# A change to a kernel

A Trainium2 kernel in Tile. Each change is traced through the code before it is run; then its result is given, and at the end why.

## The inputs

From the reference program:

~~~python
D_MODEL = 1024
BATCH = 1
SEQ = 1024
DEPTH = 1
MEM_LEN = 256
NORM_EPS = 1e-6
GDN_HEADS = 8
GDN_DK = 128
GDN_DV = 128
GDN_CONV = 4
GDN_CHUNK = 64
DIFF_HEADS = 8
DIFF_DH = 64
DIFF_Q_BLOCK = 128
MEM_HEADS = 4
MEM_DH = 256
N_BRANCH = 3
GDN_W = GDN_HEADS * GDN_DV
GDN_QKV_W = 2 * GDN_HEADS * GDN_DK + GDN_W
DIFF_W = DIFF_HEADS * 2 * DIFF_DH
MEM_W = MEM_HEADS * MEM_DH
IN_SPLITS = (GDN_QKV_W, GDN_HEADS, GDN_HEADS, GDN_W, DIFF_W, DIFF_W, DIFF_W, DIFF_W, MEM_W, MEM_W, N_BRANCH * D_MODEL)
IN_COLS = sum(IN_SPLITS)
kernel_name = "hybrid_gdn_diffattn_memxattn_gated_merge"
_drawn_inputs = setup_inputs
def setup_inputs(seed: int = 0) -> dict:
    key = jax.random.key(seed)
    ks = jax.random.split(key, 20)
    f32 = jnp.float32
    nrm = lambda k, shape, scale: jax.random.normal(k, shape, f32) * scale
    x = nrm(ks[0], (BATCH, SEQ, D_MODEL), 1.0)
    mem = nrm(ks[1], (BATCH, MEM_LEN, D_MODEL), 1.0)
    pre_norm_w = 1.0 + nrm(ks[2], (DEPTH, D_MODEL), 0.02)
    post_norm_w = 1.0 + nrm(ks[3], (DEPTH, D_MODEL), 0.02)
    w_in = nrm(ks[4], (DEPTH, D_MODEL, IN_COLS), D_MODEL ** -0.5)
    gdn_conv_w = nrm(ks[5], (DEPTH, GDN_CONV, GDN_QKV_W), GDN_CONV ** -0.5)
    gdn_a_log = jnp.log(jax.random.uniform(ks[6], (DEPTH, GDN_HEADS), f32, 1.0, 16.0))
    dt = jnp.exp(jax.random.uniform(ks[7], (DEPTH, GDN_HEADS), f32, math.log(1e-3), math.log(1e-1)))
    gdn_dt_bias = dt + jnp.log(-jnp.expm1(-dt))
    gdn_norm_w = 1.0 + nrm(ks[8], (DEPTH, GDN_DV), 0.02)
    diff_lambda = nrm(ks[9], (DEPTH, 4, DIFF_DH), 0.1)
    diff_norm_w = 1.0 + nrm(ks[10], (DEPTH, 2 * DIFF_DH), 0.02)
    mem_norm_w = 1.0 + nrm(ks[11], (DEPTH, D_MODEL), 0.02)
    w_mem_kv = nrm(ks[12], (DEPTH, D_MODEL, 2 * MEM_W), D_MODEL ** -0.5)
    w_br_gdn = nrm(ks[13], (DEPTH, GDN_W, D_MODEL), GDN_W ** -0.5)
    w_br_diff = nrm(ks[14], (DEPTH, DIFF_W, D_MODEL), DIFF_W ** -0.5)
    w_br_mem = nrm(ks[15], (DEPTH, MEM_W, D_MODEL), MEM_W ** -0.5)
    w_out = nrm(ks[16], (DEPTH, D_MODEL, D_MODEL), D_MODEL ** -0.5)
    return {"x": x, "mem": mem, "pre_norm_w": pre_norm_w, "post_norm_w": post_norm_w, "w_in": w_in, "gdn_conv_w": gdn_conv_w, "gdn_a_log": gdn_a_log, "gdn_dt_bias": gdn_dt_bias, "gdn_norm_w": gdn_norm_w, "diff_lambda": diff_lambda, "diff_norm_w": diff_norm_w, "mem_norm_w": mem_norm_w, "w_mem_kv": w_mem_kv, "w_br_gdn": w_br_gdn, "w_br_diff": w_br_diff, "w_br_mem": w_br_mem, "w_out": w_out}
def setup_inputs(seed=0):
    import zlib
    import numpy as np
    out = dict(_drawn_inputs(seed))
    spreads = {}
    factors = {'post_norm_w': 4.244,
     'gdn_norm_w': 4.863,
     'diff_lambda': 5.746,
     'diff_norm_w': 5.578,
     'mem_norm_w': 8.0}
    for name, (base, spread) in spreads.items():
        noise = np.random.default_rng([zlib.crc32(name.encode()), seed]).standard_normal(out[name].shape)
        drawn = base * np.exp(spread * noise) if base else spread * noise
        out[name] = __import__('jax').numpy.asarray(drawn.astype(out[name].dtype))
    for name, factor in factors.items():
        out[name] = (out[name] * factor).astype(out[name].dtype)
    return out
~~~

## The kernel

This version passes the check below.

~~~python
import math
from contextlib import ExitStack
import concourse.bass as bass
import concourse.tile as tile
from concourse import mybir
from concourse.masks import make_identity
from concourse._compat import with_exitstack
F32 = mybir.dt.float32
F32R = mybir.dt.float32r
AF = mybir.ActivationFunctionType
ALU = mybir.AluOpType
PSUM = bass.MemoryType.PSUM
DRAM = bass.MemoryType.DRAM
P = 128
S = 1024
D = 1024
KT = D // P
NT = S // P
H = 8
MEM = 256
EPS = 1e-6
NEG = -1.0e30
LAM_INIT = 0.8 - 0.6 * math.exp(-0.3 * 0)
C_QKV = 0
C_AB = 3072
C_Z = 3088
C_DQ = C_Z + 1024
C_DK = C_DQ + 1024
C_DV = C_DK + 1024
C_DZ = C_DV + 1024
C_MQ = C_DZ + 1024
C_MZ = C_MQ + 1024
C_G = C_MZ + 1024
def bc(ap, n):
    return ap.unsqueeze(2).to_broadcast([ap.shape[0], ap.shape[1], n])
def bm(ap, m):
    return ap.unsqueeze(1).to_broadcast([ap.shape[0], m, ap.shape[1]])
@with_exitstack
def hybrid_layer_kernel(
    ctx: ExitStack,
    tc: tile.TileContext,
    x, mem, pre_w, post_w, w_in, conv_w, a_log, dt_bias, gdn_w, lam_v, diff_w,
    mem_w, w_kv, w_bg, w_bd, w_bm, w_out, out,
):
    nc = tc.nc
    x, mem, w_in, conv_w, lam_v, w_kv, w_bg, w_bd, w_bm, w_out, out = (
        t[0] for t in (x, mem, w_in, conv_w, lam_v, w_kv, w_bg, w_bd, w_bm, w_out, out)
    )
    def pool(name, bufs=1, space=None):
        kw = {} if space is None else {"space": space}
        return tc.tile_pool(name=name, bufs=bufs, **kw)
    cp = ctx.enter_context(pool("const"))
    hp = ctx.enter_context(pool("hp"))
    yp = ctx.enter_context(pool("yp"))
    op = ctx.enter_context(pool("op"))
    wp = ctx.enter_context(pool("wp"))
    sm = ctx.enter_context(pool("sm"))
    dp = ctx.enter_context(pool("dp", space=DRAM))
    accp = ctx.enter_context(pool("accp", space=PSUM))
    uid = [0]
    def nm(s):
        uid[0] += 1
        return f"{s}_{uid[0]}"
    def ot(shape=(P, 8, P), dt=F32):
        return op.tile(list(shape), dt, name=nm("o"), tag="o", bufs=8)
    def qt(shape=(P, S), dt=F32):
        return op.tile(list(shape), dt, name=nm("q"), tag="q", bufs=8)
    def ht():
        return hp.tile([P, D], F32R, name=nm("h"), tag="h", bufs=16)
    def yt(shape=(P, S), dt=F32):
        return yp.tile(list(shape), dt, name=nm("y"), tag="y", bufs=8)
    def acc():
        return accp.tile([P, S], F32, name=nm("acc"), tag="acc", bufs=2)
    side = {}
    def side_banks(stack, n_sp, n_sc):
        side["pool"] = stack.enter_context(pool(nm("sidp"), space=PSUM))
        side["sp"], side["sc"] = n_sp, n_sc
    def sp():
        return side["pool"].tile([P, 4, P], F32, name=nm("sp"), tag="sp", bufs=side["sp"])
    def sc():
        return side["pool"].tile([P, 4, P], F32, name=nm("sc"), tag="sc", bufs=side["sc"])
    def small(shape, tag, bufs=2, dt=F32):
        return sm.tile(list(shape), dt, name=nm(tag), tag=tag, bufs=bufs)
    def cst(shape, name, dt=F32):
        return cp.tile(list(shape), dt, name=name, tag=name)
    V, A, G, T = nc.vector, nc.scalar, nc.gpsimd, nc.tensor
    first = ExitStack()
    side_banks(first, 1, 3)
    ident = cst([P, P], "ident")
    make_identity(nc, ident)
    tri = cst([P, P], "tri")
    G.memset(tri, 1.0)
    G.affine_select(tri, tri, pattern=[[1, P]], compare_op=ALU.is_ge, fill=0.0, base=0, channel_multiplier=-1)
    mneg = cst([P, P], "mneg")
    G.memset(mneg, 0.0)
    G.affine_select(mneg, mneg, pattern=[[1, P]], compare_op=ALU.is_ge, fill=NEG, base=0, channel_multiplier=-1)
    ones = cst([P, P], "ones")
    G.memset(ones, 1.0)
    mhalf = cst([P, 8], "mhalf")
    G.memset(mhalf, -0.5)
    phalf = cst([P, 8], "phalf")
    G.memset(phalf, 0.5)
    NR = 96 + 8 + 8 + 1 + 1
    rows = ot([NR, P])
    nc.sync.dma_start(rows[0:96, :], conv_w.rearrange("j (t p) -> (j t) p", p=P))
    nc.sync.dma_start(rows[96:104, :], pre_w.rearrange("o (t p) -> (o t) p", p=P))
    nc.sync.dma_start(rows[104:112, :], mem_w.rearrange("o (t p) -> (o t) p", p=P))
    nc.sync.dma_start(rows[112:113, :], gdn_w)
    nc.sync.dma_start(rows[113:114, :], diff_w)
    cols = cst([P, NR], "cols")
    pr = sp()
    T.transpose(pr[:, 0, :NR], rows, ident[:NR, :NR])
    V.tensor_copy(cols, pr[:, 0, :NR])
    prew = cols[:, 96:104]
    memw = cols[:, 104:112]
    gdnw = cols[:, 112:113]
    dfw = cst([P, 1], "dfw")
    V.tensor_scalar(dfw, cols[:, 113:114], 1.0 - LAM_INIT, None, op0=ALU.mult)
    def rpow(out_, in_, mul, add, half):
        t = small([P, 8], "rp", 4)
        n = in_.shape[-1]
        V.tensor_scalar(t[:, :n], in_, mul, add, op0=ALU.mult, op1=ALU.add)
        G.tensor_tensor(out_, t[:, :n], half[:, :n], op=ALU.pow)
    def wsplit(src):
        shape = list(src.shape)
        raw = wp.tile(shape, F32, name=nm("wr"), tag="wr", bufs=3)
        nc.sync.dma_start(raw, src)
        hi = wp.tile(shape, F32R, name=nm("wh"), tag="wh", bufs=2)
        A.copy(hi, raw)
        lo = wp.tile(shape, F32R, name=nm("wl"), tag="wl", bufs=2)
        V.tensor_tensor(lo, raw, hi.bitcast(F32), op=ALU.subtract)
        return hi, lo
    def wcols(w, j, col, ncol=P):
        return w[j * 512:(j + 1) * 512, col:col + ncol].rearrange("(k p) c -> p k c", p=P)
    side_work = []
    def tick():
        while side_work:
            try:
                next(side_work[0])
                return
            except StopIteration:
                side_work.pop(0)
    def flush():
        while side_work:
            tick()
    def gemm(w, col, hh, hl):
        ps = acc()
        for j in range(2):
            hi, lo = wsplit(wcols(w, j, col))
            for kk in range(4):
                k = 4 * j + kk
                for f in range(2):
                    sl = slice(f * 512, f * 512 + 512)
                    T.matmul(ps[:, sl], lhsT=hi[:, kk], rhs=hh[k][:, sl], start=(k == 0), stop=False)
                    T.matmul(ps[:, sl], lhsT=hi[:, kk], rhs=hl[k][:, sl], start=False, stop=False)
                for f in range(2):
                    sl = slice(f * 512, f * 512 + 512)
                    T.matmul(ps[:, sl], lhsT=lo[:, kk], rhs=hh[k][:, sl], start=False, stop=(k == 7))
                tick()
        return ps
    hh = [ht() for _ in range(KT)]
    hl = [ht() for _ in range(KT)]
    for g4 in range(2):
        xs = []
        for t4 in range(4):
            t = 4 * g4 + t4
            xt = ot((P, D))
            nc.sync.dma_start(xt, x[t * P:(t + 1) * P, :])
            junk = ot((P, D))
            ss = small([P, 1], "ss", 4)
            A.activation(junk, xt, AF.Square, accum_out=ss)
            rs = small([P, 1], "rs", 4)
            rpow(rs, ss, 1.0 / D, EPS, mhalf)
            V.tensor_scalar(xt, xt, rs, None, op0=ALU.mult)
            xs.append(xt)
        for k in range(KT):
            pt = sp()
            for t4 in range(4):
                T.transpose(pt[:, t4], xs[t4][:, k * P:(k + 1) * P], ident)
            sl = slice(g4 * 512, g4 * 512 + 512)
            pf = pt.rearrange("p a b -> p (a b)")
            A.activation(hh[k][:, sl], pf, AF.Copy, scale=prew[:, k:k + 1])
            V.scalar_tensor_tensor(hl[k][:, sl], pf, prew[:, k:k + 1], hh[k][:, sl].bitcast(F32),
                                   op0=ALU.mult, op1=ALU.subtract)
    def head_out(o, fac, wcol):
        G.tensor_tensor(o, o, bc(fac, P), op=ALU.mult)
        res = qt()
        for b in range(2):
            pt = sc()
            for c4 in range(4):
                T.transpose(pt[:, c4], o[:, 4 * b + c4], ident)
            A.activation(res[:, b * 512:(b + 1) * 512], pt.rearrange("p a b -> p (a b)"), AF.Copy, scale=wcol)
        return res
    yscr = dp.tile([KT, P, S], F32, name="yscr")
    yh, yl = [], []
    def branch(bi, os, zcol, w_b, xtile):
        oh, ol = [], []
        for n in range(KT):
            pz = gemm(w_in, zcol + n * P, hh, hl)
            sz = yt()
            A.activation(sz, pz, AF.Silu)
            V.tensor_tensor(sz, sz, os[n], op=ALU.mult)
            hi = qt((P, S), F32R)
            A.copy(hi, sz)
            lo = ot((P, S), F32R)
            V.tensor_tensor(lo, sz, hi.bitcast(F32), op=ALU.subtract)
            oh.append(hi)
            ol.append(lo)
        gts = {}
        def gate(n):
            pg = gemm(w_in, C_G + bi * D + n * P, hh, hl)
            gt = xtile()
            A.activation(gt, pg, AF.Sigmoid)
            gts[n] = gt
        ahead = 4 if bi == 2 else 1
        for n in range(ahead):
            gate(n)
        for n in range(KT):
            if n + ahead < KT:
                gate(n + ahead)
            if bi:
                yp_ = xtile()
                nc.sync.dma_start(yp_, yscr[n])
            pb = gemm(w_b, n * P, oh, ol)
            t = gts.pop(n)
            V.tensor_tensor(t, pb, t, op=ALU.mult)
            if bi:
                G.tensor_tensor(t, t, yp_, op=ALU.add)
            if bi < 2:
                nc.sync.dma_start(yscr[n], t)
            else:
                hi = yt(dt=F32R) if n < 4 else qt((P, S), F32R)
                A.copy(hi, t)
                lo = yt(dt=F32R) if n < 4 else ot((P, S), F32R)
                V.tensor_tensor(lo, t, hi.bitcast(F32), op=ALU.subtract)
                yh.append(hi)
                yl.append(lo)
    with ExitStack() as gx:
        gx.enter_context(first)
        gp = gx.enter_context(pool("gp"))
        def vtile(shape=(P, S), dt=F32):
            return gp.tile(list(shape), dt, name=nm("v"), tag="v", bufs=4)
        def et(shape=(P, 512), dt=F32):
            return gp.tile(list(shape), dt, name=nm("e"), tag="e", bufs=3)
        wab = et((P, KT, 2, 16), F32R)
        raw = et((P, KT, 16))
        nc.sync.dma_start(raw, w_in[:, C_AB:C_AB + 16].rearrange("(k p) c -> p k c", p=P))
        A.copy(wab[:, :, 0], raw)
        V.tensor_tensor(wab[:, :, 1], raw, wab[:, :, 0].bitcast(F32), op=ALU.subtract)
        pab = acc()
        for k in range(KT):
            for f in range(2):
                sl = slice(f * 512, f * 512 + 512)
                w2 = wab[:, k].rearrange("p a b -> p (a b)")
                T.matmul(pab[:32, sl], lhsT=w2, rhs=hh[k][:, sl], start=(k == 0), stop=False)
                T.matmul(pab[:32, sl], lhsT=w2, rhs=hl[k][:, sl], start=False, stop=(k == 7))
        abT = vtile((32, S))
        A.copy(abT, pab[:32])
        pt = sp()
        pv = pt.rearrange("p a b -> p (a b)")[:, :256].rearrange("p (c e) -> p c e", e=32)
        for c in range(NT):
            T.transpose(pv[:, c], abT[:, c * P:(c + 1) * P], ident[:32, :32])
        ab0 = et((P, NT, 16))
        A.copy(ab0, pv[:, :, 0:16])
        ab = gp.tile([P, NT, 16], F32, name="ab")
        V.tensor_tensor(ab, pv[:, :, 16:32], ab0, op=ALU.add)
        hdt = cst([P, 2, 8], "hdt")
        nc.sync.dma_start(hdt[:, 0], a_log.to_broadcast([P, 8]))
        nc.sync.dma_start(hdt[:, 1], dt_bias.to_broadcast([P, 8]))
        nea = cst([P, 8], "nea")
        A.activation(nea, hdt[:, 0], AF.Exp)
        V.tensor_scalar(nea, nea, -1.0, None, op0=ALU.mult)
        def hc(name):
            return gp.tile([P, 8, NT], F32, name=name)
        beta = hc("beta")
        scratch = et((P, 6, 8, NT))
        gg, xa, e, s, u, acc_s = (scratch[:, n] for n in range(6))
        aT = ab[:, :, 0:8].rearrange("p c h -> p h c")
        bT = ab[:, :, 8:16].rearrange("p c h -> p h c")
        A.activation(beta, bT, AF.Exp, scale=-1.0)
        V.tensor_scalar(beta, beta, 1.0, None, op0=ALU.add)
        V.reciprocal(beta, beta)
        V.tensor_tensor(xa, aT, bc(hdt[:, 1], NT), op=ALU.add)
        V.tensor_scalar(e, xa, -1.0, None, op0=ALU.mult)
        V.tensor_tensor(e, e, xa, op=ALU.min)
        A.activation(e, e, AF.Exp)
        V.tensor_scalar(u, e, 2.0, None, op0=ALU.add)
        V.reciprocal(u, u)
        V.tensor_tensor(s, e, u, op=ALU.mult)
        V.tensor_tensor(u, s, s, op=ALU.mult)
        V.tensor_scalar(acc_s, u, 1.0 / 19, 1.0 / 17, op0=ALU.mult, op1=ALU.add)
        for n in (15, 13, 11, 9, 7, 5, 3, 1):
            V.tensor_tensor(acc_s, acc_s, u, op=ALU.mult)
            V.tensor_scalar(acc_s, acc_s, 1.0 / n, None, op0=ALU.add)
        V.tensor_tensor(acc_s, acc_s, s, op=ALU.mult)
        V.tensor_scalar(xa, xa, 0.0, None, op0=ALU.max)
        V.tensor_scalar(acc_s, acc_s, 2.0, None, op0=ALU.mult)
        V.tensor_tensor(xa, xa, acc_s, op=ALU.add)
        V.tensor_tensor(gg, xa, bc(nea, NT), op=ALU.mult)
        gflat = gg.rearrange("p h c -> p (h c)")
        pg = sp()
        T.matmul(pg[:, 0, :64], lhsT=tri, rhs=gflat, start=True, stop=True)
        T.matmul(pg[:, 1, :64], lhsT=ones, rhs=gflat, start=True, stop=True)
        T.matmul(pg[:64, 2, :], lhsT=gflat, rhs=tri, start=True, stop=True)
        negG, negeG, eGl, eLG = (hc(n) for n in ("negG", "negeG", "eGl", "eLG"))
        f64 = lambda t: t.rearrange("p h c -> p (h c)")
        V.tensor_scalar(f64(negG), pg[:, 0, :64], -1.0, None, op0=ALU.mult)
        A.activation(f64(negeG), pg[:, 0, :64], AF.Exp)
        A.activation(f64(eGl), pg[:, 1, :64], AF.Exp)
        V.tensor_scalar(negeG, negeG, -1.0, None, op0=ALU.mult)
        V.tensor_tensor(f64(eLG), pg[:, 1, :64], f64(negG), op=ALU.add)
        A.activation(eLG, eLG, AF.Exp)
        gT = et((64, P))
        A.copy(gT, pg[:64, 2, :])
        gscr = dp.tile([64, P], F32, name="gscr")
        nc.sync.dma_start(gscr, gT)
        def conv_head(col, tile_):
            t = (col - C_QKV) // P
            ps = gemm(w_in, col, hh, hl)
            a = tile_((P, S))
            wj = lambda j: cols[:, j * 24 + t:j * 24 + t + 1]
            A.activation(a, ps, AF.Copy, scale=wj(3))
            for s_ in (1, 2, 3):
                V.scalar_tensor_tensor(a[:, s_:], ps[:, :S - s_], wj(3 - s_), a[:, s_:],
                                       op0=ALU.mult, op1=ALU.add)
            A.activation(a, a, AF.Silu)
            return a
        fj, nk, kf = hc("fj"), hc("nk"), hc("kf")
        lscr = [dp.tile([4, 4, 8, 32, 32], F32, name=nm("lscr")) for _ in range(2)]
        xscr = [dp.tile([2, 4, 4, 8, 32, 32], F32, name=nm("xscr")) for _ in range(2)]
        def transposed(src, b, ps):
            for c4 in range(4):
                c = 4 * b + c4
                T.transpose(ps[:, c4], src[:, c * P:(c + 1) * P], ident)
        def squares(src, ss):
            ps = sp()
            for f in range(2):
                sq = et()
                A.activation(sq, src[:, f * 512:f * 512 + 512], AF.Square)
                for c4 in range(4):
                    T.matmul(ps[:, 0, 4 * f + c4:4 * f + c4 + 1], lhsT=sq[:, c4 * P:(c4 + 1) * P], rhs=ones[:, 0:1],
                             start=True, stop=True)
            V.tensor_copy(ss, ps[:, 0, 0:8])
        def decay(h, gm):
            nc.sync.dma_start(gm, gscr[8 * h:8 * h + 8, :].rearrange("c i -> (c i)").partition_broadcast(P))
            G.tensor_tensor(gm, gm, bm(mneg, 8), op=ALU.add)
            for c in range(8):
                A.activation(gm[:, c], gm[:, c], AF.Exp, bias=negG[:, h, c:c + 1])
            G.tensor_tensor(gm, gm, bc(fj[:, h], P), op=ALU.mult)
        def chunk_products(dst, kT, rt, gm):
            for b in range(2):
                pl = sp()
                for c4 in range(4):
                    cs = slice((4 * b + c4) * P, (4 * b + c4 + 1) * P)
                    T.matmul(pl[:, c4], lhsT=kT[:, cs], rhs=rt[:, cs], start=True, stop=True)
                bs = slice(4 * b, 4 * b + 4)
                V.tensor_tensor(dst[:, bs], pl, gm[:, bs], op=ALU.mult)
        def key_conv(h):
            kT.append(conv_head(C_QKV + 1024 + h * P, yt))
        def key_norm(h):
            ssk = small([P, 8], "ssk")
            squares(kT[h], ssk)
            V.tensor_scalar(fj[:, h], ssk, EPS, None, op0=ALU.add)
            V.reciprocal(fj[:, h], fj[:, h])
            V.tensor_tensor(fj[:, h], fj[:, h], beta[:, h], op=ALU.mult)
            rpow(nk[:, h], ssk, 1.0, EPS, phalf)
            V.tensor_tensor(kf[:, h], fj[:, h], eLG[:, h], op=ALU.mult)
            LT.append(ot())
            decay(h, LT[h])
        def key_low(h):
            chunk_products(LT[h], kT[h], kT[h], LT[h])
            for b in range(4):
                sl = slice(32 * b, 32 * b + 32)
                nc.sync.dma_start(lscr[h // 4][b, h % 4].rearrange("c j i -> j c i"), LT[h][sl, :, sl])
        def inverses(g):
            nb = qt((P, 32, 32))
            xb = qt((P, 32, 32))
            nc.sync.dma_start(nb, lscr[g].rearrange("b h c j i -> (b h c) j i"))
            G.memset(xb, 0.0)
            G.memset(xb.rearrange("p i c -> p (i c)")[:, 0:1024:33], 1.0)
            tmp = et((P, 256))
            for j in range(31):
                m, n = 31 - j, j + 1
                tv = tmp[:, :m * n].rearrange("p (i c) -> p i c", c=n)
                V.tensor_tensor(tv, bc(nb[:, j, j + 1:32], n), bm(xb[:, j, 0:n], m), op=ALU.mult)
                V.tensor_tensor(xb[:, j + 1:32, 0:n], xb[:, j + 1:32, 0:n], tv, op=ALU.subtract)
                yield
            V.tensor_copy(nb.rearrange("p c i -> p i c"), xb)
            nc.sync.dma_start(xscr[g][0].rearrange("b h c j i -> (b h c) j i"), nb)
            nc.sync.dma_start(xscr[g][1].rearrange("b h c j i -> (b h c) j i"), xb)
        def combine(g, h4, LT):
            XT = qt((P, 8, P))
            Xd = et((P, 8, 64))
            G.memset(XT, 0.0)
            G.memset(Xd, 0.0)
            for b in range(4):
                sl = slice(32 * b, 32 * b + 32)
                nc.sync.dma_start(XT[sl, :, sl], xscr[g][0, b, h4].rearrange("c j i -> j c i"))
                if b < 3:
                    cs = slice(32 * (b % 2), 32 * (b % 2) + 32)
                    nc.sync.dma_start(Xd[sl, :, cs], xscr[g][1, b, h4].rearrange("c i j -> i c j"))
            W = et((P, 8, 32))
            pw = [sc(), sc()]
            vw = lambda p_, n: p_.rearrange("p a b -> p (a b)")[:, :8 * n].rearrange("p (c n) -> p c n", n=n)
            w0, w1 = vw(pw[0], 32), vw(pw[1], 32)
            for c in range(8):
                T.matmul(w0[32:64, c], lhsT=LT[0:32, c, 32:64], rhs=Xd[0:32, c, 0:32], start=True, stop=True)
                T.matmul(w1[96:128, c], lhsT=LT[64:96, c, 96:128], rhs=Xd[64:96, c, 0:32], start=True, stop=True)
            V.tensor_copy(W[32:64], w0[32:64])
            A.copy(W[96:128], w1[96:128])
            px = [sc(), sc()]
            x0, x1 = vw(px[0], 32), vw(px[1], 32)
            for c in range(8):
                T.matmul(x0[0:32, c], lhsT=W[32:64, c], rhs=XT[32:64, c, 32:64], start=True, stop=True)
                T.matmul(x0[32:64, c], lhsT=XT[32:64, c, 32:64], rhs=W[32:64, c], start=True, stop=True)
                T.matmul(x1[64:96, c], lhsT=W[96:128, c], rhs=XT[96:128, c, 96:128], start=True, stop=True)
            V.tensor_scalar(XT[0:32, :, 32:64], x0[0:32], -1.0, None, op0=ALU.mult)
            V.tensor_scalar(Xd[32:64, :, 0:32], x0[32:64], -1.0, None, op0=ALU.mult)
            A.activation(XT[64:96, :, 96:128], x1[64:96], AF.Copy, scale=-1.0)
            W2 = et((P, 8, 64))
            p2 = vw(sc(), 64)
            for c in range(8):
                T.matmul(p2[64:128, c], lhsT=LT[0:64, c, 64:128], rhs=Xd[0:64, c], start=True, stop=True)
            A.copy(W2[64:128], p2[64:128])
            p3 = vw(sc(), 64)
            for c in range(8):
                T.matmul(p3[0:64, c], lhsT=W2[64:128, c], rhs=XT[64:128, c, 64:128], start=True, stop=True)
            V.tensor_scalar(XT[0:64, :, 64:128], p3[0:64], -1.0, None, op0=ALU.mult)
            return XT
        def prepare(h, kT, vt, qT):
            v3 = vt.rearrange("p (c d) -> p c d", d=P)
            for b in range(2):
                pv_ = sp()
                transposed(vt, b, pv_)
                bs = slice(4 * b, 4 * b + 4)
                V.tensor_tensor(v3[:, bs], pv_, bc(nk[:, h, bs], P), op=ALU.mult)
            ssq = small([P, 8], "ssq", 4)
            squares(qT, ssq)
            AT = ot()
            decay(h, AT)
            chunk_products(AT, kT, qT, AT)
            for f in range(2):
                eg = et()
                nc.sync.dma_start(eg, gscr[8 * h + 4 * f:8 * h + 4 * f + 4, :].rearrange("c i -> (c i)").partition_broadcast(P))
                A.activation(eg, eg, AF.Exp)
                sl = slice(f * 512, f * 512 + 512)
                G.tensor_tensor(qT[:, sl], qT[:, sl], eg, op=ALU.mult)
            return v3, ssq, AT
        def scan_pair(h0, kTs, qTs, vts, ATs, XTs, ssos):
            St = [None, None]
            for c in range(8):
                cs = slice(c * P, (c + 1) * P)
                for n in range(2):
                    h, vt, Sn = h0 + n, vts[n], St[n]
                    pa = sc()
                    if c < 7:
                        T.transpose(pa[:, 1], kTs[n][:, cs], ident)
                    if c:
                        T.matmul(pa[:, 0], lhsT=kTs[n][:, cs], rhs=Sn, start=True, stop=True)
                        V.scalar_tensor_tensor(vt[:, c], pa[:, 0], negeG[:, h, c:c + 1], vt[:, c],
                                               op0=ALU.mult, op1=ALU.add)
                    if c < 7:
                        kd = small([P, P], "kd", 3)
                        A.activation(kd, pa[:, 1], AF.Copy, scale=kf[:, h, c:c + 1])
                    py = sc()
                    T.matmul(py[:, 0], lhsT=XTs[n][:, c], rhs=vt[:, c], start=True, stop=True)
                    yv = small([P, P], "yv", 3)
                    V.tensor_copy(yv, py[:, 0])
                    if c < 7:
                        T.matmul(py[:, 1], lhsT=kd, rhs=yv, start=True, stop=True)
                        So = small([P, P], f"St{n}", 2)
                        if c:
                            V.scalar_tensor_tensor(So, Sn, eGl[:, h, c:c + 1], py[:, 1], op0=ALU.mult, op1=ALU.add)
                        else:
                            V.tensor_copy(So, py[:, 1])
                        St[n] = So
                    po = sc()
                    if c:
                        T.matmul(po[:, 0], lhsT=qTs[n][:, cs], rhs=Sn, start=True, stop=False)
                    T.matmul(po[:, 0], lhsT=ATs[n][:, c], rhs=yv, start=(c == 0), stop=True)
                    A.copy(vt[:, c], po[:, 0])
                    A.activation(po[:, 0], po[:, 0], AF.Square, accum_out=ssos[n][:, c:c + 1])
        def gdn_out(vt, ssq, sso):
            V.tensor_scalar(ssq, ssq, P * EPS, P * EPS * EPS, op0=ALU.mult, op1=ALU.add)
            V.scalar_tensor_tensor(sso, sso, 1.0 / P, ssq, op0=ALU.mult, op1=ALU.add)
            G.tensor_tensor(sso, sso, mhalf, op=ALU.pow)
            return head_out(vt, sso, gdnw)
        kT, LT, XT, os, vs, qs, pre = [], [], [], [], [], [], []
        def val(h):
            vs.append(conv_head(C_QKV + 2048 + h * P, vtile))
        def qry(h):
            qs.append(conv_head(C_QKV + h * P, ot))
        def prep(h):
            pre.append(prepare(h, kT[h], vs[h], qs[h]))
        def scan(h0):
            sl = slice(h0, h0 + 2)
            ssos = [small([P, 8], "sso", 4) for _ in range(2)]
            scan_pair(h0, kT[sl], qs[sl], [t[0] for t in pre[sl]], [t[2] for t in pre[sl]], XT[sl], ssos)
            return ssos
        def outs(h0, ssos):
            for n in range(2):
                os.append(gdn_out(pre[h0 + n][0], pre[h0 + n][1], ssos[n]))
        for h in range(H + 2):
            if h < H:
                key_conv(h)
            else:
                val(h - H)
            if 1 <= h <= H:
                key_norm(h - 1)
            if h >= 2:
                key_low(h - 2)
            if h == 5:
                side_work.append(inverses(0))
        flush()
        side_work.append(inverses(1))
        for h in range(4):
            XT.append(combine(0, h, LT[h]))
        for h in range(2):
            qry(h)
        val(2)
        for h in range(2):
            prep(h)
        val(3)
        flush()
        for h in range(4):
            XT.append(combine(1, h, LT[4 + h]))
        for h0 in range(0, H, 2):
            ssos = scan(h0)
            if h0 + 2 < H:
                for h in (h0 + 2, h0 + 3):
                    if h > 3:
                        val(h)
                    qry(h)
                for h in (h0 + 2, h0 + 3):
                    prep(h)
            outs(h0, ssos)
    side_banks(ctx, 2, 2)
    xp = ctx.enter_context(pool("xp"))
    def xtile():
        return xp.tile([P, S], F32, name=nm("x"), tag="x", bufs=6)
    branch(0, os, C_Z, w_bg, xtile)
    base = xtile()
    ii = xp.tile([P, S], mybir.dt.int32, name="ii", tag="x", bufs=6)
    G.iota(ii, pattern=[[1, S]], base=-896, channel_multiplier=-1)
    G.tensor_copy(base, ii)
    G.tensor_scalar(base, base, 8.0, None, op0=ALU.mult)
    G.affine_select(base, base, pattern=[[-1, S]], compare_op=ALU.is_ge, fill=NEG, base=896, channel_multiplier=1)
    lv = xp.tile([P, 4, 64], F32, name="lv", tag="x", bufs=6)
    nc.sync.dma_start(lv, lam_v.rearrange("a b -> (a b)").partition_broadcast(P))
    pr2 = xp.tile([P, 2, 64], F32, name="pr2", tag="x", bufs=6)
    V.tensor_tensor(pr2[:, 0], lv[:, 0], lv[:, 1], op=ALU.mult)
    V.tensor_tensor(pr2[:, 1], lv[:, 2], lv[:, 3], op=ALU.mult)
    l2 = small([P, 2], "l2", 1)
    V.tensor_reduce(l2, pr2, axis=mybir.AxisListType.X, op=ALU.add)
    A.activation(l2, l2, AF.Exp)
    nlam = cst([P, 1], "nlam")
    V.tensor_tensor(nlam, l2[:, 1:2], l2[:, 0:1], op=ALU.subtract)
    V.tensor_scalar(nlam, nlam, LAM_INIT, None, op0=ALU.subtract)
    def copy_head(col):
        ps = gemm(w_in, col, hh, hl)
        a = xtile()
        A.copy(a, ps)
        return a
    LO, HI = slice(0, 64), slice(64, 128)
    def split_k(col):
        ps = gemm(w_in, col, hh, hl)
        res = []
        for a, b in ((LO, HI), (HI, LO)):
            t = yt(dt=F32R)
            A.copy(t[a], ps[a])
            V.tensor_tensor(t[b], ps[a], t[a].bitcast(F32), op=ALU.subtract)
            res.append(t)
        return res
    def split_q(col, h):
        ps = gemm(w_in, col, hh, hl)
        f = 2.0 ** (h + 1)
        res = []
        ql = xp.tile([P, S], F32R, name=nm("ql"), tag="x", bufs=6)
        for a, b in ((LO, HI), (HI, LO)):
            t = yt(dt=F32R)
            A.activation(t[a], ps[a], AF.Copy, scale=f)
            A.activation(t[b], ps[a], AF.Copy, scale=f)
            V.scalar_tensor_tensor(ql[a], ps[a], f, t[a].bitcast(F32), op0=ALU.mult, op1=ALU.subtract)
            res.append(t)
        return res, ql
    def diff_side(h, q2, ql, k2, vT):
        l0 = small([P, 8], "l0")
        sso = small([P, 8], "dso")
        scl = 0.125 * 2.0 ** -(h + 1)
        def scores(i):
            w = (i + 1) * P
            off = 896 - i * P
            mx = small([P, 2, 2], "mx", 4)
            if w <= 512:
                both = ot((P, 2, 512))
                s = [both[:, 0], both[:, 1]]
            else:
                s = [ot((P, S)), ot((P, S))]
            for m in range(2):
                st = s[m]
                r = (LO, HI)[m]
                for u in range(0, w, 512):
                    e = min(w, u + 512)
                    ps = sp().rearrange("p a b -> p (a b)")
                    T.matmul(ps[:, :e - u], lhsT=q2[m][:, i * P:(i + 1) * P], rhs=k2[m][:, u:e],
                             start=True, stop=False)
                    T.matmul(ps[:, :e - u], lhsT=ql[r, i * P:(i + 1) * P], rhs=k2[m][r, u:e],
                             start=False, stop=True)
                    V.tensor_tensor_reduce(st[:, u:e], ps[:, :e - u], base[:, off + u:off + e], 1.0,
                                           NEG if u == 0 else mx[:, 0, m:m + 1], op0=ALU.add, op1=ALU.max,
                                           accum_out=mx[:, u // 512, m:m + 1])
            ng = small([P, 2], "ng", 4)
            V.tensor_scalar(ng, mx[:, (w - 1) // 512], -scl, None, op0=ALU.mult)
            l1 = small([P, 1], "l1", 4)
            A.activation(s[0][:, :w], s[0][:, :w], AF.Exp, bias=ng[:, 0:1], scale=scl, accum_out=l0[:, i:i + 1])
            A.activation(s[1][:, :w], s[1][:, :w], AF.Exp, bias=ng[:, 1:2], scale=scl, accum_out=l1)
            c1 = small([P, 1], "c1", 4)
            V.reciprocal(c1, l1)
            V.scalar_tensor_tensor(c1, c1, l0[:, i:i + 1], nlam, op0=ALU.mult, op1=ALU.mult)
            V.scalar_tensor_tensor(s[0][:, :w], s[1][:, :w], c1, s[0][:, :w], op0=ALU.mult, op1=ALU.add)
            return s[0]
        def tokens():
            vt = ot()
            for b in range(2):
                pvv = sc()
                for c4 in range(4):
                    c = 4 * b + c4
                    T.transpose(pvv[:, c4], vT[:, c * P:(c + 1) * P], ident)
                A.copy(vt[:, 4 * b:4 * b + 4], pvv)
            return vt, ot()
        def values(i, pd):
            pT = qt((P, 8, P))
            for b in range(0, i + 1, 4):
                n = min(4, i + 1 - b)
                pp = sc()
                for c4 in range(n):
                    T.transpose(pp[:, c4], pd[:, (b + c4) * P:(b + c4 + 1) * P], ident)
                if b == 0:
                    A.copy(pT[:, b:b + n], pp[:, :n])
                else:
                    V.tensor_copy(pT[:, b:b + n], pp[:, :n])
            po = sc()
            for c in range(i + 1):
                T.matmul(po[:, 0], lhsT=pT[:, c], rhs=vt[:, c], start=(c == 0), stop=(c == i))
            A.copy(o[:, i], po[:, 0])
            A.activation(po[:, 0], po[:, 0], AF.Square, accum_out=sso[:, i:i + 1])
        prev = None
        for i in range(NT):
            pd = scores(i)
            if i == 1:
                vt, o = tokens()
            if prev is not None:
                values(i - 1, prev)
            prev = pd
        values(NT - 1, prev)
        V.tensor_tensor(l0, l0, l0, op=ALU.mult)
        V.tensor_scalar(l0, l0, EPS, None, op0=ALU.mult)
        V.scalar_tensor_tensor(sso, sso, 1.0 / P, l0, op0=ALU.mult, op1=ALU.add)
        G.tensor_tensor(sso, sso, mhalf, op=ALU.pow)
        return head_out(o, sso, dfw)
    os = []
    for h in range(H):
        k2 = split_k(C_DK + h * P)
        q2, ql = split_q(C_DQ + h * P, h)
        vT = copy_head(C_DV + h * P)
        os.append(diff_side(h, q2, ql, k2, vT))
    branch(1, os, C_DZ, w_bd, xtile)
    mh, ml = [], []
    for k in range(2):
        mh.append(ot((P, 4, MEM), F32R))
        ml.append(ot((P, 4, MEM), F32R))
    mts = []
    for t in range(2):
        mt = ot((P, D))
        nc.sync.dma_start(mt, mem[t * P:(t + 1) * P, :])
        junk = ot((P, D))
        ss = small([P, 1], "ss", 4)
        A.activation(junk, mt, AF.Square, accum_out=ss)
        rs = small([P, 1], "rs", 4)
        rpow(rs, ss, 1.0 / D, EPS, mhalf)
        V.tensor_scalar(mt, mt, rs, None, op0=ALU.mult)
        mts.append(mt)
    for k2 in range(4):
        pt = sp()
        for kk in range(2):
            for t in range(2):
                T.transpose(pt[:, 2 * kk + t], mts[t][:, (2 * k2 + kk) * P:(2 * k2 + kk + 1) * P], ident)
        for kk in range(2):
            k = 2 * k2 + kk
            src = pt[:, 2 * kk:2 * kk + 2].rearrange("p a b -> p (a b)")
            A.activation(mh[k // 4][:, k % 4], src, AF.Copy, scale=memw[:, k:k + 1])
            V.scalar_tensor_tensor(ml[k // 4][:, k % 4], src, memw[:, k:k + 1],
                                   mh[k // 4][:, k % 4].bitcast(F32), op0=ALU.mult, op1=ALU.subtract)
    mk = [ot((P, 4, MEM)) for _ in range(2)]
    for n in range(KT):
        pm = acc()
        for j in range(2):
            hi, lo = wsplit(wcols(w_kv, j, n * P))
            for kk in range(4):
                T.matmul(pm[:, :MEM], lhsT=hi[:, kk], rhs=mh[j][:, kk], start=(j + kk == 0), stop=False)
                T.matmul(pm[:, :MEM], lhsT=hi[:, kk], rhs=ml[j][:, kk], start=False, stop=False)
                T.matmul(pm[:, :MEM], lhsT=lo[:, kk], rhs=mh[j][:, kk], start=False, stop=(j == 1 and kk == 3))
        V.tensor_copy(mk[n // 4][:, n % 4], pm[:, :MEM])
    mv = [ot((P, D)) for _ in range(2)]
    for f in range(2):
        pm = acc()
        for k in range(KT):
            hi, lo = wsplit(w_kv[k * P:(k + 1) * P, D + f * 512:D + (f + 1) * 512])
            for t in range(2):
                ts_ = slice(t * P, (t + 1) * P)
                T.matmul(pm[:, t * 512:(t + 1) * 512], lhsT=mh[k // 4][:, k % 4, ts_], rhs=hi, start=(k == 0), stop=False)
                T.matmul(pm[:, t * 512:(t + 1) * 512], lhsT=mh[k // 4][:, k % 4, ts_], rhs=lo, start=False, stop=False)
                T.matmul(pm[:, t * 512:(t + 1) * 512], lhsT=ml[k // 4][:, k % 4, ts_], rhs=hi, start=False, stop=(k == 7))
        for t in range(2):
            A.copy(mv[t][:, f * 512:(f + 1) * 512], pm[:, t * 512:(t + 1) * 512])
    def mem_side(h, q2):
        pT = [ot((P, S)) for _ in range(2)]
        for i2 in range(4):
            ps = sp().rearrange("p (a b) c -> p a (b c)", a=2)
            for a in range(2):
                i = 2 * i2 + a
                for d in range(2):
                    n = 2 * h + d
                    T.matmul(ps[:, a], lhsT=q2[d][:, i * P:(i + 1) * P], rhs=mk[n // 4][:, n % 4],
                             start=(d == 0), stop=(d == 1))
            mx = small([P, 2], "mmx", 4)
            V.tensor_reduce(mx, ps, axis=mybir.AxisListType.X, op=ALU.max)
            V.tensor_scalar(mx, mx, -1.0 / 16, None, op0=ALU.mult)
            pm = xp.tile([P, 2, MEM], F32, name=nm("pm"), tag="x", bufs=6)
            lm = small([P, 2], "lm", 4)
            for a in range(2):
                A.activation(pm[:, a], ps[:, a], AF.Exp, bias=mx[:, a:a + 1], scale=1.0 / 16,
                             accum_out=lm[:, a:a + 1])
            V.reciprocal(lm, lm)
            G.tensor_tensor(pm, pm, bc(lm, MEM), op=ALU.mult)
            pp = sp()
            for mt in range(2):
                for a in range(2):
                    T.transpose(pp[:, 2 * mt + a], pm[:, a, mt * P:(mt + 1) * P], ident)
            for mt in range(2):
                V.tensor_copy(pT[mt][:, i2 * 256:(i2 + 1) * 256], pp[:, 2 * mt:2 * mt + 2].rearrange("p a b -> p (a b)"))
        res = []
        for d in range(2):
            r = qt()
            cs = slice(h * 256 + d * P, h * 256 + (d + 1) * P)
            for f in range(2):
                sl = slice(f * 512, f * 512 + 512)
                po = sc().rearrange("p a b -> p (a b)")
                for mt in range(2):
                    T.matmul(po, lhsT=mv[mt][:, cs], rhs=pT[mt][:, sl], start=(mt == 0), stop=(mt == 1))
                A.copy(r[:, sl], po)
            res.append(r)
        return res
    os = []
    for h in range(4):
        q2 = [copy_head(C_MQ + h * 256 + d * P) for d in range(2)]
        os.extend(mem_side(h, q2))
    branch(2, os, C_MZ, w_bm, xtile)
    wh = [ht() for _ in range(KT)]
    wl = [ht() for _ in range(KT)]
    for k in range(KT):
        for f in range(2):
            sl = slice(f * 512, f * 512 + 512)
            raw = wp.tile([P, 512], F32, name=nm("wr"), tag="wr", bufs=3)
            nc.sync.dma_start(raw, w_out[k * P:(k + 1) * P, sl])
            A.copy(wh[k][:, sl], raw)
            V.tensor_tensor(wl[k][:, sl], raw, wh[k][:, sl].bitcast(F32), op=ALU.subtract)
    pw = xtile()
    nc.sync.dma_start(pw, post_w.to_broadcast([P, D]))
    for t in range(NT):
        ts_ = slice(t * P, (t + 1) * P)
        xr = xtile()
        nc.sync.dma_start(xr, x[ts_, :])
        po = acc()
        for k in range(KT):
            for lt, rt in ((yh, wh), (yh, wl), (yl, wh)):
                for f in range(2):
                    T.matmul(po[:, f * 512:(f + 1) * 512], lhsT=lt[k][:, ts_], rhs=rt[k][:, f * 512:(f + 1) * 512],
                             start=(k == 0 and lt is yh and rt is wh), stop=(k == 7 and lt is yl))
        res = xtile()
        rs = small([P, 1], "frs", 2)
        A.activation(res, po, AF.Square, accum_out=rs)
        rpow(rs, rs, 1.0 / D, EPS, mhalf)
        V.scalar_tensor_tensor(res, po, rs, pw, op0=ALU.mult, op1=ALU.mult)
        G.tensor_tensor(res, res, xr, op=ALU.add)
        nc.sync.dma_start(out[ts_, :], res)
_INS = ["x", "mem", "pre_norm_w", "post_norm_w", "w_in", "gdn_conv_w", "gdn_a_log", "gdn_dt_bias", "gdn_norm_w",
        "diff_lambda", "diff_norm_w", "mem_norm_w", "w_mem_kv", "w_br_gdn", "w_br_diff", "w_br_mem", "w_out"]
_OUT = (1, 1024, 1024)
def kernel(**inputs):
    import numpy as _np
    import concourse.bacc as _bacc
    from concourse.bass_utils import run_bass_kernel_spmd as _run
    nc = _bacc.Bacc("TRN2", target_bir_lowering=False, num_devices=1)
    arrays, args = {}, []
    for name in _INS:
        a = _np.ascontiguousarray(inputs[name])
        arrays[f"in_{name}_dram"] = a
        args.append(nc.dram_tensor(f"in_{name}_dram", a.shape, mybir.dt.from_np(a.dtype), kind="ExternalInput").ap())
    args.append(nc.dram_tensor("out_0_dram", _OUT, F32, kind="ExternalOutput").ap())
    with tile.TileContext(nc) as tc:
        hybrid_layer_kernel(tc, *args)
    r = _run(nc, [arrays], core_ids=[0])
    return r.results[0]["out_0_dram"]
~~~

## The check

Each version is built for the chip and then run in the instruction-level simulator with its race detector on. The run must end, and the outputs must be finite and agree with the reference within bounds. A version can fail by a data race, a semaphore race, a deadlock, NaN or inf, wrong values, a read of memory that it has not written, or a refusal by the build. The simulator fills memory that was never written with NaN and refuses most reads of bytes that still belong to an earlier tile. Tile gives a tile its slot at its first write; tiles of one tag take their slots in the order in which the code first writes them, while other ready work may be reordered; a deadlock over slots is found when the kernel is built. The race detector takes semaphore waits and drains, with what follows from them, as order. Queue order serves between TensorE's matmuls and transposes, except in the row-tile case below; on another engine it does not order a compute instruction's write after an earlier compute instruction's read, whatever the distance. It also counts as data races, when nothing orders them, two engines on one PSUM bank and 32-partition quadrant, reads included; two matmuls from different row tiles of one tiling mode into one bank and quadrant; and two Pool instructions in which different Q7 cores both read or both write the same 16 partitions, the cores being counted from each operand's start partition. A wait on an engine's compute instruction covers its earlier compute instructions. Most reads of SBUF or PSUM bytes last written under another tensor's name are refused, padding included.

## Change 1, to the kernel above

~~~diff
--- before.py
+++ after.py
@@ -101,7 +101,7 @@
     phalf = cst([P, 8], "phalf")
     G.memset(phalf, 0.5)
     NR = 96 + 8 + 8 + 1 + 1
-    rows = ot([NR, P])
+    rows = yt([NR, P])
     nc.sync.dma_start(rows[0:96, :], conv_w.rearrange("j (t p) -> (j t) p", p=P))
     nc.sync.dma_start(rows[96:104, :], pre_w.rearrange("o (t p) -> (o t) p", p=P))
     nc.sync.dma_start(rows[104:112, :], mem_w.rearrange("o (t p) -> (o t) p", p=P))
@@ -166,15 +166,14 @@
             t = 4 * g4 + t4
             xt = ot((P, D))
             nc.sync.dma_start(xt, x[t * P:(t + 1) * P, :])
-            junk = ot((P, D))
             ss = small([P, 1], "ss", 4)
-            A.activation(junk, xt, AF.Square, accum_out=ss)
+            A.activation(qt((P, D)), xt, AF.Square, accum_out=ss)
             rs = small([P, 1], "rs", 4)
             rpow(rs, ss, 1.0 / D, EPS, mhalf)
             V.tensor_scalar(xt, xt, rs, None, op0=ALU.mult)
             xs.append(xt)
         for k in range(KT):
-            pt = sp()
+            pt = sc()
             for t4 in range(4):
                 T.transpose(pt[:, t4], xs[t4][:, k * P:(k + 1) * P], ident)
             sl = slice(g4 * 512, g4 * 512 + 512)
@@ -184,6 +183,8 @@
                                    op0=ALU.mult, op1=ALU.subtract)
     def head_out(o, fac, wcol):
         G.tensor_tensor(o, o, bc(fac, P), op=ALU.mult)
+        return channels(o, wcol)
+    def channels(o, wcol):
         res = qt()
         for b in range(2):
             pt = sc()
@@ -365,13 +366,13 @@
             V.tensor_tensor(fj[:, h], fj[:, h], beta[:, h], op=ALU.mult)
             rpow(nk[:, h], ssk, 1.0, EPS, phalf)
             V.tensor_tensor(kf[:, h], fj[:, h], eLG[:, h], op=ALU.mult)
-            LT.append(ot())
-            decay(h, LT[h])
+            LTs.append(ot())
+            decay(h, LTs[h])
         def key_low(h):
-            chunk_products(LT[h], kT[h], kT[h], LT[h])
+            chunk_products(LTs[h], kT[h], kT[h], LTs[h])
             for b in range(4):
                 sl = slice(32 * b, 32 * b + 32)
-                nc.sync.dma_start(lscr[h // 4][b, h % 4].rearrange("c j i -> j c i"), LT[h][sl, :, sl])
+                nc.sync.dma_start(lscr[h // 4][b, h % 4].rearrange("c j i -> j c i"), LTs[h][sl, :, sl])
         def inverses(g):
             nb = qt((P, 32, 32))
             xb = qt((P, 32, 32))
@@ -388,17 +389,20 @@
             V.tensor_copy(nb.rearrange("p c i -> p i c"), xb)
             nc.sync.dma_start(xscr[g][0].rearrange("b h c j i -> (b h c) j i"), nb)
             nc.sync.dma_start(xscr[g][1].rearrange("b h c j i -> (b h c) j i"), xb)
-        def combine(g, h4, LT):
-            XT = qt((P, 8, P))
+        def combine(g, h4):
+            LT = LTs[4 * g + h4]
+            XT.append(qt((P, 8, P)))
+            Xt = XT[4 * g + h4]
             Xd = et((P, 8, 64))
-            G.memset(XT, 0.0)
+            G.memset(Xt, 0.0)
             G.memset(Xd, 0.0)
             for b in range(4):
                 sl = slice(32 * b, 32 * b + 32)
-                nc.sync.dma_start(XT[sl, :, sl], xscr[g][0, b, h4].rearrange("c j i -> j c i"))
+                nc.sync.dma_start(Xt[sl, :, sl], xscr[g][0, b, h4].rearrange("c j i -> j c i"))
                 if b < 3:
                     cs = slice(32 * (b % 2), 32 * (b % 2) + 32)
                     nc.sync.dma_start(Xd[sl, :, cs], xscr[g][1, b, h4].rearrange("c i j -> i c j"))
+            yield
             W = et((P, 8, 32))
             pw = [sc(), sc()]
             vw = lambda p_, n: p_.rearrange("p a b -> p (a b)")[:, :8 * n].rearrange("p (c n) -> p c n", n=n)
@@ -408,25 +412,28 @@
                 T.matmul(w1[96:128, c], lhsT=LT[64:96, c, 96:128], rhs=Xd[64:96, c, 0:32], start=True, stop=True)
             V.tensor_copy(W[32:64], w0[32:64])
             A.copy(W[96:128], w1[96:128])
+            yield
             px = [sc(), sc()]
             x0, x1 = vw(px[0], 32), vw(px[1], 32)
             for c in range(8):
-                T.matmul(x0[0:32, c], lhsT=W[32:64, c], rhs=XT[32:64, c, 32:64], start=True, stop=True)
-                T.matmul(x0[32:64, c], lhsT=XT[32:64, c, 32:64], rhs=W[32:64, c], start=True, stop=True)
-                T.matmul(x1[64:96, c], lhsT=W[96:128, c], rhs=XT[96:128, c, 96:128], start=True, stop=True)
-            V.tensor_scalar(XT[0:32, :, 32:64], x0[0:32], -1.0, None, op0=ALU.mult)
+                T.matmul(x0[0:32, c], lhsT=W[32:64, c], rhs=Xt[32:64, c, 32:64], start=True, stop=True)
+                T.matmul(x0[32:64, c], lhsT=Xt[32:64, c, 32:64], rhs=W[32:64, c], start=True, stop=True)
+                T.matmul(x1[64:96, c], lhsT=W[96:128, c], rhs=Xt[96:128, c, 96:128], start=True, stop=True)
+            V.tensor_scalar(Xt[0:32, :, 32:64], x0[0:32], -1.0, None, op0=ALU.mult)
             V.tensor_scalar(Xd[32:64, :, 0:32], x0[32:64], -1.0, None, op0=ALU.mult)
-            A.activation(XT[64:96, :, 96:128], x1[64:96], AF.Copy, scale=-1.0)
+            A.activation(Xt[64:96, :, 96:128], x1[64:96], AF.Copy, scale=-1.0)
+            yield
             W2 = et((P, 8, 64))
             p2 = vw(sc(), 64)
             for c in range(8):
                 T.matmul(p2[64:128, c], lhsT=LT[0:64, c, 64:128], rhs=Xd[0:64, c], start=True, stop=True)
             A.copy(W2[64:128], p2[64:128])
+            yield
             p3 = vw(sc(), 64)
             for c in range(8):
-                T.matmul(p3[0:64, c], lhsT=W2[64:128, c], rhs=XT[64:128, c, 64:128], start=True, stop=True)
-            V.tensor_scalar(XT[0:64, :, 64:128], p3[0:64], -1.0, None, op0=ALU.mult)
-            return XT
+                T.matmul(p3[0:64, c], lhsT=W2[64:128, c], rhs=Xt[64:128, c, 64:128], start=True, stop=True)
+            V.tensor_scalar(Xt[0:64, :, 64:128], p3[0:64], -1.0, None, op0=ALU.mult)
+            yield
         def prepare(h, kT, vt, qT):
             v3 = vt.rearrange("p (c d) -> p c d", d=P)
             for b in range(2):
@@ -480,12 +487,12 @@
                     T.matmul(po[:, 0], lhsT=ATs[n][:, c], rhs=yv, start=(c == 0), stop=True)
                     A.copy(vt[:, c], po[:, 0])
                     A.activation(po[:, 0], po[:, 0], AF.Square, accum_out=ssos[n][:, c:c + 1])
-        def gdn_out(vt, ssq, sso):
+        def out_scale(vt, ssq, sso):
             V.tensor_scalar(ssq, ssq, P * EPS, P * EPS * EPS, op0=ALU.mult, op1=ALU.add)
             V.scalar_tensor_tensor(sso, sso, 1.0 / P, ssq, op0=ALU.mult, op1=ALU.add)
             G.tensor_tensor(sso, sso, mhalf, op=ALU.pow)
-            return head_out(vt, sso, gdnw)
-        kT, LT, XT, os, vs, qs, pre = [], [], [], [], [], [], []
+            G.tensor_tensor(vt, vt, bc(sso, P), op=ALU.mult)
+        kT, LTs, XT, os, vs, qs, pre = [], [], [], [], [], [], []
         def val(h):
             vs.append(conv_head(C_QKV + 2048 + h * P, vtile))
         def qry(h):
@@ -496,44 +503,46 @@
             sl = slice(h0, h0 + 2)
             ssos = [small([P, 8], "sso", 4) for _ in range(2)]
             scan_pair(h0, kT[sl], qs[sl], [t[0] for t in pre[sl]], [t[2] for t in pre[sl]], XT[sl], ssos)
-            return ssos
-        def outs(h0, ssos):
             for n in range(2):
-                os.append(gdn_out(pre[h0 + n][0], pre[h0 + n][1], ssos[n]))
+                out_scale(pre[h0 + n][0], pre[h0 + n][1], ssos[n])
+        def outs(h0):
+            for n in range(2):
+                os.append(channels(pre[h0 + n][0], gdnw))
         for h in range(H + 2):
             if h < H:
                 key_conv(h)
             else:
-                val(h - H)
+                (val, qry)[h - H](0)
             if 1 <= h <= H:
                 key_norm(h - 1)
             if h >= 2:
                 key_low(h - 2)
             if h == 5:
                 side_work.append(inverses(0))
-        flush()
+                side_work.extend(combine(0, h4) for h4 in range(4))
         side_work.append(inverses(1))
-        for h in range(4):
-            XT.append(combine(0, h, LT[h]))
-        for h in range(2):
-            qry(h)
-        val(2)
+        side_work.extend(combine(1, h4) for h4 in range(4))
+        val(1)
+        qry(1)
         for h in range(2):
             prep(h)
-        val(3)
+        for h0 in range(0, H, 2):
+            while len(XT) < h0 + 2:
+                tick()
+            scan(h0)
+            nxt = (h0 + 2, h0 + 3)
+            if h0 + 2 < H:
+                qry(h0 + 2)
+                if h0:
+                    outs(h0 - 2)
+                qry(h0 + 3)
+                val(h0 + 2)
+                val(h0 + 3)
+                for h in nxt:
+                    prep(h)
         flush()
-        for h in range(4):
-            XT.append(combine(1, h, LT[4 + h]))
-        for h0 in range(0, H, 2):
-            ssos = scan(h0)
-            if h0 + 2 < H:
-                for h in (h0 + 2, h0 + 3):
-                    if h > 3:
-                        val(h)
-                    qry(h)
-                for h in (h0 + 2, h0 + 3):
-                    prep(h)
-            outs(h0, ssos)
+        outs(H - 4)
+        outs(H - 2)
     side_banks(ctx, 2, 2)
     xp = ctx.enter_context(pool("xp"))
     def xtile():
~~~

### Trace

1. Diff in order.
- `rows` moves from tag `o` to tag `y` (bufs 8).
- The eight `junk` tiles move from `o` to `q` (bufs 8).
- The input transposes move from `sp` (1 bank) to `sc` (3 banks).
- `head_out` is split, with its second half now `channels`.
- `LT` is renamed `LTs`.
- `combine` becomes a generator with five yields. It appends to `XT` in its first stage and touches `q`, `e` and `sc`.
- `gdn_out` becomes `out_scale`, run inside `scan`.
- The driver is rewritten: `qry(0)` moves to h = 9, the combines go on `side_work`, `val(1)`, `qry(1)`, `prep(0)`, `prep(1)` follow, and `outs` lags by one pair.

2. `rows = yt([NR, P])`. `yt` takes the shape, and `list(shape)` gives [114, 128]. Its last read is the transpose into `pr`. The `y` tag then takes kT0 to kT7, which is nine tiles over eight slots. kT7 can use a slot freed long before, because nothing reads `rows` later. Closed by `T.transpose(pr[:, 0, :NR], rows, ...)`.

3. `A.activation(qt((P, D)), xt, AF.Square, accum_out=ss)` writes a full [128, 1024] F32 scratch and nobody reads it. Eight such tiles fit the eight `q` slots. The eight `xt` fit the eight `o` slots. `pt = sc()` has the same [P, 4, P] shape as before, one bank. Both readers take `pf` after the four transposes. Nothing is unwritten here.

4. `channels(o, wcol)` reads what `out_scale` wrote, through `G.tensor_tensor(vt, vt, bc(sso, P), op=ALU.mult)`. The operands are SBUF, which Pool may use. The product is the same as in `head_out`, and `diff_side` still calls `head_out`. Values agree.

5. Ticks. `gemm` has 2 × 4 inner trips, so eight ticks each. `side_work` is filled at the end of the h = 5 trip, after `key_low(3)`, so all of `lscr[0]` is written. The gemms of h = 6, 7, 8 (`val(0)`) and 9 (`qry(0)`) give ticks 1 to 32. `inverses(0)` yields for j = 0 to 30 in ticks 1 to 31. Tick 32 runs its tail, meets StopIteration, pops, and goes on in the `while` to stage 1 of combine(0,0).

6. Stages of a combine: s1 is the memsets and loads. s2 is `W` (reads LT). s3 is the `px` products. s4 is `W2` and `p2` (reads LT for the last time). s5 is `p3`. The following tick pops it and runs s1 of the next. `val(1)` and `qry(1)` give ticks 33 to 48:
- combine(0,0): s2 to s5 in 33 to 36.
- combine(0,1): 37 to 41.
- combine(0,2): 42 to 46, s4 in 45.
- combine(0,3): s1 in 47, s2 in 48. Its s3 and s4 fall in ticks 49 and 50, inside `qry(2)`, which is after `scan(0)`.

7. Could `scan` read an XT that is only begun? `while len(XT) < h0 + 2` looks only at the length. For scan(0), XT0 and XT1 finished in ticks 36 and 41. For scan(2), XT2 finished in 46 and XT3 in 51. `inverses(1)` runs from tick 52 to its tail in 83, combine(1,0) in 83 to 87, combine(1,1) in 88 to 92, combine(1,2) in 93 to 97, combine(1,3) in 98 to 102. The gemms of the h0 = 2 trip cover ticks 81 to 112, so scan(4) and scan(6) would read complete tiles. That suspicion fails.

8. Tag `q`: nb0 and xb0 are freed, then XT0 to XT3, then nb1 and xb1, at most six live. Later XT4 to XT7 with two results is six. At the end there are eight results. Eight slots suffice in code order.

9. Tag `o`, bufs 8. LTs0 to LTs7 fill all eight by h = 8. Where does qs0, the ninth, get its slot? Its first write is `A.activation(a, ps, AF.Copy, scale=wj(3))` in the h = 9 trip, while LTs0 is last read in tick 35, later in the code. The work between is `key_low(7)` on `sp` and the gemm of `val(1)`. The conv of `qry(0)` keeps one of the two `acc` tiles, and `val(1)` takes the other. The `sc` tiles of combine(0,0) come before any that needs qs0. That work can be scheduled past the stalled write, LTs0 is released, and qs0 goes on. No cycle.

10. Next in `o`:
- qs1 takes LTs1's slot (last read in tick 40).
- AT0 in `prep(0)` takes LTs2's slot (tick 45).
- AT1 in `prep(1)` needs a further one.

Holding slots at that point are LTs3, LTs4, LTs5, LTs6, LTs7, qs0, qs1 and AT0, eight in all. AT1 would be the ninth.

11. Which of the eight can be released before AT1? qs0, qs1 and AT0 are read to the last trip of `scan_pair(0)` (`lhsT=qTs[n][:, cs]`, `lhsT=ATs[n][:, c]`). LTs4 to LTs7 wait for the combines of group 1. LTs3 waits for s4 of combine(0,3), in tick 50. Only LTs3 might come by reordering, as the slot for qs0 did.

12. Can s3 and s4 of combine(0,3) go ahead of scan(0)? Both take `sc()` tiles (`px`, `p2`). Tiles of one tag are first written in code order, and scan(0) stands earlier with its own `sc` tiles. At c = 0, n = 1, the first write of `po` is `T.matmul(po[:, 0], lhsT=ATs[n][:, c], rhs=yv, start=(c == 0), stop=True)`, since the matmul under `if c:` is skipped. That write reads AT1.

13. The cycle: AT1 needs an `o` slot. The only candidate is LTs3's, freed after `p2` in s4. `p2` is an `sc` tile that comes after scan(0)'s `po`. `po` needs AT1. Releasing qs0, qs1 or AT0 instead needs the c = 7 trip, which also comes after that `po` in `sc` order. No schedule breaks this.

14. Does the earlier version escape it? There, group 0's four combines all ended before `qry(0)`, so LTs4 to LTs7, two queries and two ATs made exactly eight. The new order keeps LTs3 as well, which is the one too many.

15. Remaining places. In `e` (3 slots), Xd and W of combine(0,3) stay live across `prep`. One slot still turns over for `sq` and `eg`, so this is slow but not a cycle. Tag `v`: abT is freed after its transposes, vs0 to vs3 fit four, and vs4 follows `outs(0)`.

16. Weighing: values, initialisation and XT completeness hold. The `o`/`sc` slot cycle at AT1 is certain on every schedule and is met while the kernel is built, before anything runs. The forecast is a deadlock over slots.

Verdict before the run: it deadlocks (chance of passing: 4 in 100).

### Result

The version deadlocked.

~~~text
DeadlockException: Deadlock detected!
Tile o_304_2082 (needed by I-2083, InstDMACopy from kernel.py::346) is waiting for a slot of tag 'o' of pool 'op' (bufs=8); all of that tag's slots are held by o_156_934, o_172_1051, o_191_1190, o_207_1323, o_223_1456, o_235_1573, o_286_1990, o_293_2023.
Tile sp_306_2100 (needed by I-2101, InstMatmult from kernel.py::356) is waiting for a slot of tag 'sp' of pool 'sidp_1' (bufs=1); all of that tag's slots are held by sp_305_2094.
Tile acc_427_2610 (needed by I-2617, InstMatmult from kernel.py::154) is waiting for a slot of tag 'acc' of pool 'accp' (bufs=2); all of that tag's slots are held by acc_403_2394, acc_419_2527.
Tile wh_437_2696 (needed by I-2697, InstTensorCopy from kernel.py::129) is waiting for a slot of tag 'wh' of pool 'wp' (bufs=2); all of that tag's slots are held by wh_429_2613, wh_432_2651.
Tile wr_568_3244 (needed by I-3245, InstDMACopy from kernel.py::127) is waiting for a slot of tag 'wr' of pool 'wp' (bufs=3); all of that tag's slots are held by wr_436_2694, wr_439_2732, wr_560_3175.
If the tiles on a line above must be live at the same time, raise bufs= for their tag or give some of them another tag.
  line 810, in kernel: with tile.TileContext(nc) as tc:
~~~

## Trying a fix

Step 13 found this cycle. `o_304_2082` is AT1; the eight holders, in order, are LTs3 to LTs7, qs0, qs1 and AT0. The `sp`, `acc`, `wh` and `wr` lines are queues behind it. The repair must finish `combine(0, 3)` before `prep(1)`.

~~~diff
--- before.py
+++ after.py
@@ -525,4 +525,6 @@
         val(1)
         qry(1)
+        while len(side_work) > 5:
+            tick()
         for h in range(2):
             prep(h)
~~~

After tick 48 six entries remain; ticks 49 to 52 finish combine(0,3), free LTs3 and start `inverses(1)`. AT1 then makes exactly eight `o` tiles. The new risk is `tmp` held in `e` across the first preps, leaving two slots; later, Xd and W of combine(1,0) leave one across `prep(2)` and `prep(3)`, which still rotates. `q` peaks at seven or eight, and every XT is complete before its scan. A hidden race remains possible. Chance of passing: 86 in 100.

The patched version passed the check.

The pass bears out that freeing LTs3 before AT1 breaks the cycle; the patched version was not run on a chip. The patch cures the fault for the check. "must finish `combine(0, 3)`" is too strong, since its fourth stage frees LTs3; the fifth and the first step of `inverses(1)` are extra. Ticks 49 to 52, which all stood inside the gemm of `qry(2)`, are now traced ahead of the preps. Between the two preps would be another place.

## Why change 1 failed

Tile keeps the first writes of one tag in code order; the stated check gives this rule, and it decides the case. The message names the `o` holders but no `sc` wait, so the `sc` half of the cycle rests on the code. Before the change all four combines of group 0 were traced ahead of the first query, so LTs3 was released before any scan could stand in front of its last read.

On a chip. The build stops while the instructions are being ordered, so no program exists and nothing reaches a chip.

The trace in hindsight. The forecast was right. Steps 10 to 13 decided it: the listed holders are those the message names, and AT1 is the waiting tile. The tick counts of step 6 recount, with the fourth stage of combine(0,3) in tick 50.

Step 9's doubt is settled, since the first query was placed and so LTs0 was released. Step 12's `sc` half is confirmed by no line of the message; the pass of the patched version, which traces that stage ahead of the scan, agrees with it. Step 7's claim that XT4 to XT7 are complete before their scans agrees with that pass too, although the patched version traces ticks 49 to 52 before the preps. Step 14's count of eight fits both passing versions.

To carry over. When side work that holds the last read of a tile is spread over later calls as ticks, count the ticks up to each new tile of that tag. If the freeing stage is traced after a consumer of the new tile and shares a slot tag with it, the order of first writes can close a cycle.
